# Hymba block: state-space scan, windowed attention, branch mixing and feed-forward

A Trainium2 kernel in Tile, and a series of changes to it. Each change is traced through the code, then its result is given.

The kernel normalises the input, projects it to `U` and to key, value and query heads, and runs a chunked state-space scan beside windowed attention. Both branches are then projected into the residual tiles `x`, and a feed-forward part follows. The projections to `U`, to the heads and into `x` use `mm3`, which sums three products of operands split into high and low float32r parts. SBUF tiles share one-slot tags such as A0 to A12, so a tile gets its slot only when the earlier tile of that tag has no reader left, and data dependencies are tracked by the scheduler. Between `pst.enter_context(pe.pin(True))` and `pst.close()`, pinned PE instructions are also chained one behind another by `tc.issue_after(self.last)`, and the transposes there rotate over the banks that `abank` hands out.

## The inputs

The reference program's inputs, by name, type and shape:

~~~text
x: float32 [1, 1024, 1024]
c: float32 [1, 1024]
w_mod: float32 [1, 1024, 6144]
b_mod: float32 [1, 6144]
norm1_w: float32 [1, 1024]
w_in: float32 [1, 1024, 1280]
lam_re: float32 [1, 32, 64]
lam_im: float32 [1, 32, 64]
log_dt: float32 [1, 32]
ssm_b_re: float32 [1, 32, 64, 16]
ssm_b_im: float32 [1, 32, 64, 16]
ssm_c_re: float32 [1, 32, 16, 64]
ssm_c_im: float32 [1, 32, 16, 64]
ssm_d: float32 [1, 512]
w_glu: float32 [1, 512, 512]
b_glu: float32 [1, 512]
q_norm_w: float32 [1, 64]
k_norm_w: float32 [1, 64]
rel_bias: float32 [32, 8]
sinks: float32 [1, 8]
out_norm_ssm: float32 [1, 512]
out_norm_attn: float32 [1, 512]
w_out: float32 [1, 1024, 1024]
norm2_w: float32 [1, 1024]
w_up: float32 [1, 1024, 5632]
conv_w: float32 [1, 3, 5632]
conv_b: float32 [1, 5632]
w_down: float32 [1, 2816, 1024]
~~~

## The kernel

This version passes the check below. Parts that the changes do not touch are left out, as marked.

~~~python
import itertools
import math
from contextlib import ExitStack, contextmanager
import concourse.bass as bass
import concourse.tile as tile
from concourse import mybir
from concourse._compat import with_exitstack
F32 = mybir.dt.float32
F32R = mybir.dt.float32r
I32 = mybir.dt.int32
AF = mybir.ActivationFunctionType
ALU = mybir.AluOpType
ADD, SUB, MUL, MAX, MIN = ALU.add, ALU.subtract, ALU.mult, ALU.max, ALU.min
L = 1024
D = 1024
NG, NP, NH = 32, 64, 16
T = 8
NC_ = L // T
DH = 64
FFT = 22
VW = 383
SMALL = {}
_off = 0
for _n, _w in (
    ("lam_re", 32), ("lam_im", 32), ("log_dt", 32), ("sgn", 1), ("nsgn", 1), ("neg", 1), ("eps", 1), ("sink", 8),
    ("b_mod", 48), ("n1w", 8), ("n2w", 8), ("b_glu", 4), ("conv_w", 132), ("conv_b", 44),
    ("ons", 4), ("ona", 4), ("qw", 1), ("kw", 1), ("dskip", 8), ("eye16", 16), ("mod16", 16),
):
    SMALL[_n] = (_off, _w)
    _off += _w
NSMALL = _off
PICK = {
    "EI": "a", "EK": "a", "EP": "aaaaaaaav", "ET": "a", "EU": "avaaavaa", "EV": "a", "EW": "a",
    "EZ": "a", "NS0": "a", "NS1": "aav", "PM": "pppvppppp", "QH": "a", "ZH": "a", "YB": "67566556",
}
MOD_AT = (12, 14, 15, 13, 10, 12, 14, 12, 14, 10, 13, 15, 15, 15, 15, 12)
def pick(name, i):
    return PICK[name][i % len(PICK[name])]
LN2 = math.log(2.0)
LN2_HI = 0.693359375
LN2_LO = LN2 - LN2_HI
MAGIC = 12582912.0
TP1 = 6.28125
TP2 = 0.0019350051879882812
TP3 = 2.0 * math.pi - TP1 - TP2
HP1 = 1.5703125
HP2 = math.pi / 2 - HP1
PI_LO = 3.1415925
@with_exitstack
def hymba_kernel(ctx, tc, xT, c, wmod, wu, wkvq, small, consts, relb, pq, wglu, wout, wup, wdn, out):
    nc = tc.nc
    pool = ctx.enter_context(tc.tile_pool(name="sb", bufs=1))
    pp = ctx.enter_context(tc.tile_pool(name="ps", bufs=1, space=bass.MemoryType.PSUM))
    dp = ctx.enter_context(tc.tile_pool(name="dr", bufs=1, space=bass.MemoryType.DRAM))
    bank = [pp.tile([128, 512], F32, name=f"bk{i}") for i in range(8)]
    SIZES = {"HA": 2048, "HB": 2048, "S16": 4128, "XQ": 4096}
    def new(tag, dt=F32):
        return pool.tile([128, SIZES.get(tag, 1024)], dt, tag=tag, name="t" + tag)
    class RT:
        def __init__(self, ap):
            self.r = ap
            self.f = ap.bitcast(F32)
        def __getitem__(self, key):
            return RT(self.r[key])
    def newr(tag):
        return RT(new(tag, F32R))
    vec, act, pol, sync = nc.vector, nc.scalar, nc.gpsimd, nc.sync
    class PE:
        def __init__(self):
            self.pinned, self.last = False, None
        def issue(self, f, a, k):
            if not self.pinned:
                return f(*a, **k)
            with (tc.issue_after(self.last) if self.last is not None else ExitStack()):
                i = f(*a, **k)
            self.last = i.ins
            return i
        def matmul(self, *a, **k):
            return self.issue(nc.tensor.matmul, a, k)
        def transpose(self, *a, **k):
            return self.issue(nc.tensor.transpose, a, k)
        @contextmanager
        def pin(self, on):
            was, self.pinned = self.pinned, on
            yield
            self.pinned = was
    pe = PE()
    def tt(eng, o, a, b, op):
        return eng.tensor_tensor(out=o, in0=a, in1=b, op=op)
    def ts(o, a, s1, op0, s2=None, op1=None):
        if s2 is None:
            vec.tensor_scalar(out=o, in0=a, scalar1=s1, scalar2=None, op0=op0)
        else:
            vec.tensor_scalar(out=o, in0=a, scalar1=s1, scalar2=s2, op0=op0, op1=op1)
    def stt(o, a, s, b, op0, op1):
        return vec.scalar_tensor_tensor(out=o, in0=a, scalar=s, in1=b, op0=op0, op1=op1)
    ENG = {"v": vec, "p": pol, "a": act}
    def cpy(e, o, i):
        if e == "a":
            act.copy(o, i)
        else:
            ENG[e].tensor_copy(out=o, in_=i)
    def split(x, src, hi_eng="a", lo_eng="v"):
        hi, lo = x
        cpy(hi_eng, hi.r, src)
        tt(ENG[lo_eng], lo.r, src, hi.f, SUB)
    def mm3(o, a, b, start, stop, chain=False):
        pe.matmul(o, a[0].r, b[0].r, start=start, stop=False, skip_group_check=chain)
        pe.matmul(o, a[0].r, b[1].r, start=False, stop=False, skip_group_check=chain)
        pe.matmul(o, a[1].r, b[0].r, start=False, stop=stop, skip_group_check=chain)
    def sl(x, cols):
        return x[0][:, cols], x[1][:, cols]
    def gh(ap):
        return ap.rearrange("p (g h) -> p g h", h=16)
    def half(t):
        return t[:, 0:512], t[:, 512:1024]
    sm = pool.tile([128, NSMALL], F32, name="sm")
    sync.dma_start(out=sm, in_=small)
    def S(name, j=0, n=None):
        o, w = SMALL[name]
        return sm[:, o + j:o + (w if n is None else j + n)]
    cn = pool.tile([128, 384], F32, name="cn")
    ident, ones, bdiag = cn[:, 0:128], cn[:, 128:256], cn[:, 256:384]
    early = new("S16")
    cact = new("X7")
    sync.dma_start(out=cact, in_=c.partition_broadcast(128))
    act.activation(out=cact, in_=cact, func=AF.Silu)
    cad = dp.tile([1024], F32, name="cad")
    sync.dma_start(out=cad, in_=cact[0:1, :])
    mod = pool.tile([128, 48], F32, name="mod")
    mods = pool.tile([128, 16], F32, name="mods")
    def emit_mod(j, st, ca):
        sync.dma_start(out=st, in_=wmod[j])
        vec.tensor_tensor_reduce(
            out=st, in0=st, in1=ca, scale=1.0, scalar=S("b_mod", j, 1), op0=MUL, op1=ADD,
            accum_out=mod[:, j:j + 1],
        )
    eps = S("eps")
    def rsqrt_mean(o, t_, ps, n):
        act.activation(out=o, in_=ps, func=AF.Abs_reciprocal_sqrt, scale=1.0 / n, bias=eps)
        act.activation(out=t_, in_=o, func=AF.Square, scale=math.sqrt(0.5 / n))
        stt(t_, ps, n * 1e-6, t_, ADD, MUL)
        return stt(o, t_, -1.5, o, ADD, MUL)
    ab, na = [0], [3]
    def abank():
        ab[0] = (ab[0] + 1) % na[0]
        return bank[4 + ab[0]]
    sb_ = [0]
    def sbank():
        sb_[0] = (sb_[0] + 1) % 3
        return bank[5 + sb_[0]]
    mb = [0]
    def mbank():
        mb[0] = (mb[0] + 1) % 4
        return bank[mb[0]]
    evc = {}
    def evac(o, i, key):
        evc[key] = evc.get(key, -1) + 1
        cpy(pick("E" + key, evc[key]), o, i)
    def xtiles():
        xq = new("XQ")
        return [xq[:, k * 1024:(k + 1) * 1024] for k in range(4)] + [new(f"X{k}") for k in range(4, 8)]
    Bu = pool.tile([128, 32], F32, name="Bu")
    n1s = pool.tile([128, 8], F32, name="n1s")
    ts(n1s, S("n1w"), -1.0, MUL)
    hT, wus = [], []
    for k in range(8):
        if k < 2:
            t_ = newr(("HA", "HB")[k])
            hT.append((t_[:, 0:1024], t_[:, 1024:2048]))
        else:
            hT.append((newr(f"H{2 * k}"), newr(f"H{2 * k + 1}")))
    wux = newr("XQ")
    jt = new("A12")[:, 0:512]
    xs = [new("X4"), new("X5"), new("X6"), early[:, 3072:4096]]
    wst = None
    for k in range(8):
        xk = xs[k % 4]
        sync.dma_start(out=xk, in_=xT[k])
        emit_mod(8 + k, early[:, (k % 3) * 1024:(k % 3 + 1) * 1024], cact)
        if k % 2 == 0:
            wst = new(("W0", "A10")[k // 2 % 2])
# ... lines 183 to 185 left out
        split(w, wst[:, (k % 2) * 512:(k % 2) * 512 + 512])
        stt(mods[:, k:k + 1], mod[:, 8 + k:9 + k], 1.0, n1s[:, k:k + 1], ADD, MUL)
        hi, lo = hT[k]
        act.activation(out=hi.r, in_=xk, func=AF.Identity, scale=mods[:, k:k + 1])
        stt(lo.r, xk, mods[:, k:k + 1], hi.f, MUL, SUB)
        sq = new(("A11", "A1")[k % 2])
        act.activation(out=sq, in_=xk, func=AF.Square)
        if k == 0:
            sync.dma_start(out=cn, in_=consts[:, 0:384])
        for h in range(2):
            pe.matmul(bank[6 + h], ones, sq[:, h * 512:h * 512 + 512], start=(k == 0), stop=(k == 7))
        if k == 1:
            Q12, P12, Bs_t = new("W1"), new("U5"), new("U4")
            sync.dma_start(out=Q12, in_=pq[0])
            sync.dma_start(out=P12, in_=pq[1])
        for j in range(6):
            mm3(bank[j], sl(hT[k], slice(j, 1024, T)), w, k == 0, k == 7)
    rstd = new("X6")
    rc = pool.tile([128, 8], F32, name="rc")
    rtmp = new("A11")
    for h in range(2):
        hs = slice(h * 512, h * 512 + 512)
        normed1 = rsqrt_mean(rstd[:, hs], rtmp[:, hs], bank[6 + h], D).ins
    for j in range(T):
        pe.matmul(bank[7][:, j:j + 1], rstd[0:1, j:1024:T], ones[0:1, 0:1], start=True, stop=True)
    act.copy(rc, bank[7][:, 0:8])
    U = new("S16")[:, 0:4096]
    Uv = U.rearrange("p (g d h) -> p g d h", d=8, h=16)
    def u_out(j, b):
        if pick("EU", j) == "a":
            act.activation(out=Uv[:, :, 7 - j, :], in_=gh(b), func=AF.Identity, scale=rc[:, j:j + 1])
        else:
            ts(Uv[:, :, 7 - j, :], gh(b), rc[:, j:j + 1], MUL)
    for j in range(6):
        u_out(j, bank[j])
    for j, b in ((6, bank[6]), (7, bank[0])):
        for k in range(8):
            mm3(b, sl(hT[k], slice(j, 1024, T)), wus[k], k == 0, k == 7)
        u_out(j, b)
    mst = [new("X4"), new("X5"), new("A4")]
    with tc.issue_after(normed1):
        for k in range(8):
            emit_mod(k, mst[k % 3], cact)
    shs = pool.tile([128, 16], F32R, name="shs")
    shr = RT(shs.rearrange("p (k s) -> p k s", s=2))
    act.copy(shr.r[:, :, 0], mod[:, 0:8])
    tt(vec, shr.r[:, :, 1], mod[:, 0:8], shr.f[:, :, 0], SUB)
    def shift_u():
        b = mbank()
        for k in range(8):
            s_ = [shs[:, 2 * k + i:2 * k + i + 1].to_broadcast([128, 128]) for i in range(2)]
            pe.matmul(b, s_[0], wus[k][0].r, start=(k == 0), stop=False)
            pe.matmul(b, s_[0], wus[k][1].r, start=False, stop=False)
            pe.matmul(b, s_[1], wus[k][0].r, start=False, stop=(k == 7))
        tmp = new("A9")[:, 0:512]
        tt(vec, gh(tmp), gh(b), S("mod16").rearrange("p (o h) -> p o h", o=1).to_broadcast([128, 32, 16]), MUL)
        vec.tensor_reduce(out=Bu, in_=gh(tmp), axis=mybir.AxisListType.X, op=ADD)
    Q1, Q2 = Q12[:, 0:512], Q12[:, 512:1024]
    P1, P2 = P12[:, 0:512], P12[:, 512:1024]
    Bbt = pool.tile([128, 528], F32, name="Bbt")
    vec.memset(Bbt[:, 512:528], 0.0)
    Bb, Bsw, s5 = Bbt[:, 0:512], Bs_t[:, 0:512], Bs_t[:, 512:1024]
    V = [s5[:, i * 32:(i + 1) * 32] for i in range(12)]
    pwt = s5[:, 384:512]
    PWr = pool.tile([128, 288], F32, name="PWr").rearrange("p (g d) -> p g d", d=9)
    PWi = pool.tile([128, 288], F32, name="PWi").rearrange("p (g d) -> p g d", d=9)
    def dexp(o, x_, n_, r, p):
        ts(n_, x_, 1.0 / LN2, MUL, MAGIC, ADD)
        ts(n_, n_, -MAGIC, ADD)
        stt(r, n_, -LN2_HI, x_, MUL, ADD)
        stt(r, n_, -LN2_LO, r, MUL, ADD)
        ts(p, r, 1.0 / 5040.0, MUL)
        for q in (720.0, 120.0, 24.0, 6.0, 2.0, 1.0):
            stt(p, p, 1.0 / q, r, ADD, MUL)
        ts(n_, n_, 127.0, MIN, -127.0, MAX)
        ts(n_, n_, 127.0, ADD, 8388608.0, MUL)
        vec.tensor_copy(out=r.bitcast(I32), in_=n_)
        stt(o, p, 1.0, r, ADD, MUL)
    lr, dt, mag, th, sn, cs = V[0:6]
    ts(lr, S("lam_re"), -1e-4, MIN)
# ... lines 266 to 270 left out
    def trig(o, quarter):
        n_, r = V[6], V[7]
        if quarter:
            ts(n_, th, 1.0 / (2 * math.pi), MUL, 0.25, ADD)
            ts(n_, n_, MAGIC, ADD)
        else:
            ts(n_, th, 1.0 / (2 * math.pi), MUL, MAGIC, ADD)
        ts(n_, n_, -MAGIC, ADD)
        stt(r, n_, -TP1, th, MUL, ADD)
        if quarter:
            ts(r, r, HP1, ADD)
        stt(r, n_, -TP2, r, MUL, ADD)
        if quarter:
            ts(r, r, HP2, ADD)
        stt(r, n_, -TP3, r, MUL, ADD)
        ts(r, r, PI_LO, MIN, -PI_LO, MAX)
        act.activation(out=o, in_=r, func=AF.Sin)
    trig(sn, False)
    trig(cs, True)
# ... lines 290 to 308 left out
    def cpow(dst, n, src, by):
        o = pwt[:, 0:32 * n].rearrange("p (g d) -> p g d", d=n)
        xr, xi = PWr[:, :, src:src + n], PWi[:, :, src:src + n]
        yr = PWr[:, :, by:by + 1].to_broadcast([128, 32, n])
        yi = PWi[:, :, by:by + 1].to_broadcast([128, 32, n])
        dr, di = PWr[:, :, dst:dst + n], PWi[:, :, dst:dst + n]
        tt(vec, dr, xr, yr, MUL)
        tt(vec, o, xi, yi, MUL)
        tt(vec, dr, dr, o, SUB)
        tt(vec, di, xr, yi, MUL)
        tt(vec, o, xi, yr, MUL)
        tt(vec, di, di, o, ADD)
# ... lines 321 to 323 left out
    def bg(v):
        return v.rearrange("p (g o) -> p g o", o=1).to_broadcast([128, 32, 16])
    f2, t2 = V[0], V[1]
    ts(t0, fi, S("nsgn"), MUL)
    ts(f2, fr, S("nsgn"), MUL)
    ts(t2, fi, -1.0, MUL)
    tt(vec, gh(Bb), gh(Q1), bg(fr), MUL)
    tt(vec, gh(jt), gh(Q2), bg(t0), MUL)
    tt(vec, Bb, Bb, jt, ADD)
    tt(vec, gh(Bsw), gh(Q2), bg(f2), MUL)
    tt(vec, gh(jt), gh(Q1), bg(t2), MUL)
    tt(vec, Bsw, Bsw, jt, ADD)
    act.activation(out=P1, in_=P1, func=AF.Identity, scale=S("sgn"))
    act.activation(out=P2, in_=P2, func=AF.Identity, scale=S("neg"))
    def outer(eng, o, tmp, g0, ng, nd, u, v):
        o = o.rearrange("p (g d h) -> p g d h", d=nd, h=16)
        tmp = tmp.rearrange("p (g d h) -> p g d h", d=nd, h=16)
        shp = [128, ng, nd, 16]
        def bx(w_):
            return gh(w_)[:, g0:g0 + ng, :].rearrange("p g (o h) -> p g o h", o=1).to_broadcast(shp)
        def by(w_):
            return w_[:, g0:g0 + ng, 0:nd].rearrange("p g (d o) -> p g d o", o=1).to_broadcast(shp)
        tt(eng, o, bx(u), by(PWr), MUL)
        tt(eng, tmp, bx(v), by(PWi), MUL)
        return tt(eng, o, o, tmp, ADD).ins
    IB = [new(f"A{5 + i}") for i in range(4)]
    hp = ctx.enter_context(ExitStack())
    hp.enter_context(tc.high_priority(0))
    for i in range(4):
        tmp = new("A10") if i == 3 else IB[i + 1]
        with tc.issue_after(normed1):
            built = outer(vec, IB[i], tmp, 8 * i, 8, 8, Bb, Bsw)
    hp.close()
    sA, sB = new("X4"), new("X5")
    scr = [(sA[:, 0:512], sB[:, 0:512]), (sA[:, 512:1024], sB[:, 512:1024])]
    kq = pool.tile([128, 1], F32, name="kq")
    stt(kq, S("qw"), 0.125, S("kw"), MUL, MUL)
    kk = newr("XQ")
    KH, KL = [kk[:, 0:1024], kk[:, 1024:2048]], [kk[:, 2048:3072], kk[:, 3072:4096]]
    vtok = new("A11")
    qx = new("X7")
    qn = []
    bcol = pool.tile([128, 6], F32, name="bcol")
    brow = pool.tile([2, 128 * 2], F32, name="brow")
    def head_w(t):
        wst = new("W0")
        sync.dma_start(out=wst, in_=wkvq[t])
        w = (newr(f"U{2 * (t % 2)}"), newr(f"U{2 * (t % 2) + 1}"))
        split(w, wst)
# ... lines 373 to 379 left out
        vec.tensor_copy(out=r, in_=b[0:2, 0:128])
        with pe.pin(False):
            pe.matmul(b2[:, 0:1], r, ones[0:2, 0:1], start=True, stop=True)
        vec.tensor_copy(out=bcol[:, t:t + 1], in_=b2[:, 0:1])
        return w
    def head_mm(b, w, k, hs):
        mm3(b, sl(w, slice(k * 128, k * 128 + 128)), sl(hT[k], hs), k == 0, k == 7)
    def head_out(t, h, b):
        hs = slice(h * 512, h * 512 + 512)
        dst = (qx if t < 2 else qn[t - 2])[:, hs]
        bc = bcol[:, t:t + 1]
        tt(vec, dst, b, rstd[:, hs], MUL)
        if t == 1:
            act.activation(out=dst, in_=dst, func=AF.Identity, bias=bc)
            b2 = abank()
            for q in range(4):
                pe.transpose(b2[:, q * 128:(q + 1) * 128], dst[:, q * 128:(q + 1) * 128], ident)
            evac(vtok[:, hs], b2, "V")
            return
        sq, rs = scr[h]
        act.activation(out=sq, in_=dst, func=AF.Square, bias=bc)
        b2 = abank()
        pe.matmul(b2, bdiag, sq, start=True, stop=True)
        rsqrt_mean(rs, sq, b2, DH)
        stt(dst, dst, bc, rs, ADD, MUL)
        if t == 0:
            ts(dst, dst, kq, MUL)
            for kv in range(2):
                p0, p1 = slice(kv * 64, kv * 64 + 64), slice(64 - kv * 64, 128 - kv * 64)
                kh, kl = KH[kv][:, hs], KL[kv][:, hs]
                act.copy(kh.r[p0, :], dst[p0, :])
                act.copy(kh.r[p1, :], dst[p0, :])
# ... lines 412 to 414 left out
    def head(t):
        w = head_w(t)
        yield
        for h in range(2):
            b = mbank()
            for k in range(8):
                head_mm(b, w, k, halves[h])
                if k == 7:
                    with pe.pin(False):
                        head_out(t, h, b)
                yield
    pst = ExitStack()
    pst.enter_context(pe.pin(True))
    shift_u()
    h0 = itertools.chain(*[head(t) for t in range(4)])
    next(h0)
    WJt = [new(f"A{9 + i}") for i in range(4)]
    def emit_wj(i):
        b = abank()
        for q in range(4):
            g = 4 * i + q
            pe.transpose(b[:, q * 128:(q + 1) * 128], IB[g // 8][:, (g % 8) * 128:(g % 8 + 1) * 128], ident)
        evac(WJt[i // 2][:, (i % 2) * 512:(i % 2 + 1) * 512], b, "W")
    UTt = [None] * 4
    def emit_ut(i):
        if i % 2 == 0:
            UTt[i // 2] = new(f"A{i // 2}")
        b = abank()
        for q in range(4):
            g = 4 * i + q
            pe.transpose(b[:, q * 128:(q + 1) * 128], U[:, g * 128:(g + 1) * 128], ident)
        for q in range(4):
            g = 4 * i + q
            act.activation(out=UTt[i // 2][:, (g % 8) * 128:(g % 8 + 1) * 128], in_=b[:, q * 128:(q + 1) * 128], func=AF.Identity, bias=Bu[:, g:g + 1])
    for i in range(8):
        emit_ut(i)
        if i == 3:
            next(h0)
    for i in range(8):
        emit_wj(i)
    def UT(g):
        return UTt[g // 8][:, (g % 8) * 128:(g % 8 + 1) * 128]
    def WJ(g):
        return WJt[g // 8][:, (g % 8) * 128:(g % 8 + 1) * 128]
    scan = new("S16")
    SR = scan[:, 0:2064].rearrange("p (g c) -> p g c", c=129)
    SI = scan[:, 2064:4128].rearrange("p (g c) -> p g c", c=129)
    for i in range(4):
        br_, bi_ = abank(), abank()
        for q in range(4):
            for par in range(2):
                g = 2 * (4 * i + q) + par
                ps = slice(par * 64, par * 64 + 64)
                pe.matmul(br_[ps, q * 128:(q + 1) * 128], WJ(g)[:, 0:64], UT(g), start=True, stop=True)
                pe.matmul(bi_[ps, q * 128:(q + 1) * 128], WJ(g)[:, 64:128], UT(g), start=True, stop=True)
        if i:
            next(h0)
        evac(SR[:, 4 * i:4 * i + 4, 1:129], br_.rearrange("p (g c) -> p g c", c=128), "I")
        if i != 1:
            next(h0)
        evac(SI[:, 4 * i:4 * i + 4, 1:129], bi_.rearrange("p (g c) -> p g c", c=128), "I")
    vec.memset(SR[:, :, 0:1], 0.0)
    vec.memset(SI[:, :, 0:1], 0.0)
    pst.close()
    CAt = [new(f"A{i}") for i in (5, 6, 7, 8, 4)]
    later = ExitStack()
    later.enter_context(tc.issue_after(built))
    for i in range(4):
        outer(vec, CAt[i][:, 0:1008], CAt[i + 1][:, 0:1008], 7 * i, 7, 9, P1, P2)
    for q in range(2):
        outer(vec, CAt[4][:, q * 288:(q + 1) * 288], CAt[4][:, 600:888], 28 + 2 * q, 2, 9, P1, P2)
    later.close()
    def CA(g):
        return CAt[g // 7][:, (g % 7) * 144:(g % 7 + 1) * 144]
    em, mid = new("A9"), new("A10")
    rb = em[0:32, 128:136]
    mask = em[:, 256:384]
    vd = dp.tile([8, 128 * VW], F32, name="vd")
    vdv = vd.rearrange("h (p v) -> p h v", v=VW)
    sync.dma_start(out=em[0:32, 0:128], in_=consts[0:32, 384:512])
    sync.dma_start(out=rb, in_=relb)
    pol.memset(mask, -1e30)
    kd = dp.tile([16, 32, 240], F32, name="kd")
    kz = em[0:16, 512:624]
    pol.memset(kz, 0.0)
    sync.dma_start(out=kd[:, :, 0:112], in_=kz.rearrange("p (o x) -> p o x", o=1).to_broadcast([16, 32, 112]))
    rbk = [abank(), abank()]
    for h in range(8):
        pe.matmul(rbk[h // 4][:, (h % 4) * 128:(h % 4 + 1) * 128], rb[:, h:h + 1].to_broadcast([32, 128]),
                  em[0:32, 0:128], start=True, stop=True)
    for j in range(2):
        act.copy(mid[:, j * 512:(j + 1) * 512], rbk[j])
    mk = mask.rearrange("p (o v) -> p o v", o=1)
    sync.dma_start(out=vdv[:, :, 0:128], in_=mk.to_broadcast([128, 8, 128]))
    sync.dma_start(out=vdv[:, :, 256:VW], in_=mk[:, :, 0:127].to_broadcast([128, 8, 127]))
    sync.dma_start(out=vdv[:, :, 128:256], in_=mid.rearrange("p (h v) -> p h v", h=8))
    ka = new("A12")
    kav = ka.rearrange("p (i d h) -> p i d h", d=8, h=16)
    for i2 in range(2):
        b = abank()
        for i1 in range(4):
            for q in range(4):
                g = 8 * q + 4 * i2 + i1
                pe.matmul(b[32 * q:32 * q + 32, i1 * 128:(i1 + 1) * 128], Bbt[:, g * 16:g * 16 + 32], CA(g)[:, 0:128],
                          start=True, stop=True, tile_position=(0, 32 * q))
        evac(ka[:, i2 * 512:(i2 + 1) * 512], b, "K")
    ddv = pool.tile([128, 128], F32, name="ddt").rearrange("p (i h) -> p i h", h=16)
    tt(vec, ddv, S("dskip").rearrange("p (i o) -> p i o", o=1).to_broadcast([128, 8, 16]),
       S("eye16").rearrange("p (o h) -> p o h", o=1).to_broadcast([128, 8, 16]), MUL)
    tt(vec, kav[:, :, 0, :], kav[:, :, 0, :], ddv, ADD)
    for q in range(4):
        sync.dma_start(out=kd[:, 8 * q:8 * q + 8, 112:240],
                       in_=ka[32 * q:32 * q + 16, :].rearrange("p (g x) -> p g x", x=128))
    Tb = [new("A9").rearrange("p (h j) -> p h j", h=4), new("A10").rearrange("p (h j) -> p h j", h=4)]
    for kv in range(2):
        flat = vd[4 * kv:4 * kv + 4, 127:127 + 128 * (VW - 1)]
        sync.dma_start(out=Tb[kv], in_=flat.rearrange("h (p v) -> p h v", v=VW - 1)[:, :, 0:256])
    with pe.pin(True):
        for _ in range(17):
            next(h0, None)
    for _ in h0:
        pass
    last = [(t, w, h, mbank()) for t, w in [(t, head_w(t)) for t in (4, 5)] for h in range(2)]
# ... lines 538 to 542 left out
    ep = pool.tile([128, 14 * 16], F32, name="ep")
# ... lines 544 to 556 left out
    def cmac(l, dst, src, n):
        step = max(1, 512 // n)
        for g0 in range(0, 16, step):
            g1 = min(16, g0 + step)
            shp = [128, g1 - g0, n]
            tp = bank[7][:, 0:(g1 - g0) * n].rearrange("p (g c) -> p g c", c=n)
            e_r = er[l][:, g0:g1].rearrange("p (g o) -> p g o", o=1).to_broadcast(shp)
# ... lines 564 to 577 left out
    QS = {}
# ... lines 579 to 593 left out
    def WI(g):
        return WIt[g // 16][:, (g % 16) * 128:(g % 16 + 1) * 128]
# ... lines 596 to 642 left out
    bw = pool.tile([128, 8], F32, name="bw")
# ... lines 644 to 647 left out
    bg2 = pool.tile([128, 4], F32, name="bg2")
    ts(bg2, S("b_glu"), 0.5, MUL)
    for h in range(2):
# ... lines 651 to 667 left out
        for n in range(4):
            src = zT[n][:, hs]
            stt(src, src, bw[:, n:n + 1], rss, MUL, MUL)
            mx[n, h] = half(newr(f"A{n + 4 * h}"))
            split(mx[n, h], src)
    def branch_norm(h):
        src = [yT[h][i // 2][:, i % 2, :] for i in range(4)]
        tg_ = (("U4", "U5"), ("H4", "H5"))[h]
        (acc, sq), (rs, yt) = half(new(tg_[0])), half(new(tg_[1]))
        act.activation(out=acc, in_=src[0], func=AF.Square)
        for m in range(1, 4):
            act.activation(out=sq, in_=src[m], func=AF.Square)
            tt(vec, acc, acc, sq, ADD)
        b = bank[(7, 0)[h]]
        pe.matmul(b, ones, acc, start=True, stop=True)
        rsqrt_mean(rs, yt, b, 512)
        for m in range(4):
            yo = (yt, sq)[m % 2]
            stt(yo, src[m], bw[:, 4 + m:5 + m], rs, MUL, MUL)
            mx[4 + m, h] = half(newr(f"H{8 + 4 * h + m}"))
            split(mx[4 + m, h], yo)
    hp = ctx.enter_context(ExitStack())
    hp.enter_context(tc.high_priority(0))
    yT = [[new(f"U{2 * h + j}").rearrange("p (i t) -> p i t", i=2) for j in range(2)] for h in range(2)]
    att = pool.tile([128, 16 * 20], F32, name="att")
    for n in range(8):
        av = bank[2]
        for kv in range(2):
            u = 2 * n + kv
            w_ = 256 if n else 128
            k0 = (n - 1) * 128 if n else 0
            P = new(("H4", "H5", "A12")[u % 3])[:, 0:4 * w_].rearrange("p (i j) -> p i j", i=4)
            PT = new(("H6", "H7")[u % 2])
            m_, ng, su, es, rd = [att[:, 20 * u + 4 * z:20 * u + 4 * z + 4] for z in range(5)]
            for i2 in range(2):
                b = bank[i2]
                for i1 in range(2):
                    o = b[:, i1 * 256:i1 * 256 + w_]
# ... lines 706 to 708 left out
                for i1 in range(2):
                    i = 2 * i2 + i1
                    vec.tensor_tensor_reduce(
                        out=P[:, i, :], in0=b[:, i1 * 256:i1 * 256 + w_], in1=Tb[kv][:, i, 256 - w_:256],
                        scale=1.0, scalar=S("sink", 4 * kv + i, 1), op0=ADD, op1=MAX, accum_out=m_[:, i:i + 1],
                    )
            ts(ng, m_, -1.0, MUL)
            tt(vec, es, S("sink", 4 * kv, 4), m_, SUB)
            with tc.issue_after(gelus[7]):
                act.activation(out=es, in_=es, func=AF.Exp)
                for i in range(4):
                    act.activation(out=P[:, i, :], in_=P[:, i, :], func=AF.Exp, bias=ng[:, i:i + 1],
                                   accum_out=su[:, i:i + 1])
            tt(vec, rd, su, es, ADD)
            unit.append(vec.reciprocal(out=rd, in_=rd).ins)
            tt(ENG[pick("PM", u)], P, P, rd.rearrange("p (i o) -> p i o", o=1).to_broadcast([128, 4, w_]), MUL)
            nb = w_ // 128
            for kb in range(nb):
                b = bank[3 + kb]
                for i in range(4):
                    pe.transpose(b[:, i * 128:(i + 1) * 128], P[:, i, kb * 128:kb * 128 + 128], ident)
                evac(PT[:, kb * 512:kb * 512 + 512], b, "P")
            for kb in range(nb):
                blk = (n - 1 + kb) if n else 0
                pe.matmul(av[kv * 64:kv * 64 + 64, :], vtok[:, blk * 128 + kv * 64:blk * 128 + kv * 64 + 64],
                          PT[:, kb * 512:kb * 512 + 512], start=(kb == 0), stop=(kb == nb - 1))
        for j in range(2):
            evac(yT[n // 4][j][:, :, (n % 4) * 128:(n % 4) * 128 + 128],
                 av[:, 256 * j:256 * j + 256].rearrange("p (i q) -> p i q", i=2), "T")
        if n % 4 == 3:
            branch_norm(n // 4)
    hp.close()
    xq = new("XQ")
    x = [xq[:, k * 1024:(k + 1) * 1024] for k in range(4)] + [new(f"X{k}") for k in range(4, 8)]
    ld = [0]
    slots = [("U0", "U1"), ("U4", "U5"), ("U0", "U1")]
    slots += [(("U4", "U5"), ("U2", "U3"), ("U0", "U1"))[i % 3] for i in range(5)]
    def wload(src):
        i = ld[0]
        ld[0] += 1
        st = new("W0" if i < 4 else f"W{i % 2}")
        sync.dma_start(out=(st if len(src.shape) == 2 else st.rearrange("p (d c) -> p d c", d=2)), in_=src)
        w = (newr(slots[i][0]), newr(slots[i][1]))
        split(w, st)
        return w
    n2s = pool.tile([128, 8], F32, name="n2s")
    ts(n2s, S("n2w"), -1.0, MUL)
    wo2 = wout.rearrange("d p (b c) -> b p d c", b=2)
    def proj(d, h, br_i, b, w):
        for k in range(4):
            mm3(b, sl(w, slice((d % 2) * 512 + k * 128, (d % 2) * 512 + k * 128 + 128)), mx[4 * br_i + k, h], k == 0, k == 3)
        hs = slice(h * 512, h * 512 + 512)
        g1 = mod[:, 16 + d:17 + d]
        if br_i == 0:
            i = act.activation(out=x[d][:, hs], in_=b, func=AF.Identity, scale=g1)
            pol.dma_start(out=x[d][:, hs], in_=xT[d][:, hs], accum_op=ADD)
            return i
        return stt(x[d][:, hs], b, g1, x[d][:, hs], MUL, ADD)
    ma = new("S16")
    cact3 = ma[:, 0:1024]
    sync.dma_start(out=cact3, in_=cad.partition_broadcast(128))
    mst = [ma[:, 1024 * i:1024 * i + 1024] for i in (1, 2, 3)]
    order = (4, 5, 6, 7, 0, 1, 2, 3)
    wS = {}
    for i, d in enumerate(order):
        if i % 2 == 0:
            st = new("W0")
            sync.dma_start(out=st.rearrange("p (d c) -> p d c", d=2), in_=wo2[0, :, d:d + 2])
            t_ = newr(("HA", "HB")[(i // 2 + 1) % 2])
            w = (t_[:, 0:1024], t_[:, 1024:2048])
            split(w, st)
        wS[d] = w
        for h in range(2 if d > 3 else 1):
            proj(d, h, 0, bank[5 + h], w)
        for q in (2 * i, 2 * i + 1):
            with tc.issue_after(unit[MOD_AT[q]]):
                emit_mod(24 + q, mst[q % 3], cact3)
    for k in range(8):
        stt(mods[:, 8 + k:9 + k], mod[:, 32 + k:33 + k], 1.0, n2s[:, k:k + 1], ADD, MUL)
    ht, A = {}, {}
    def spots(*tags):
        out_ = []
        for tag in tags:
            t_ = newr(tag)
            out_ += [half(t_[:, i:i + 1024]) for i in range(0, min(4096, SIZES.get(tag, 1024)), 1024)]
        return out_
    def normed(k, h, rs):
        t_ = ht[k, h]
        stt(t_, x[k][:, h * 512:h * 512 + 512], mods[:, 8 + k:9 + k], rs, MUL, MUL)
        act.activation(out=t_, in_=t_, func=AF.Identity, bias=mod[:, 24 + k:25 + k])
    def operand(i, k, v):
        split(A[i][k], v, "a", "v")
# ... lines 801 to 804 left out
    def raw(f, which):
        i = ri[0]
        ri[0] += 1
        t_ = new(raws[i] if i < LEADS else (("X4", "W0"), ("X5", "W1"))[which][f % 2])
        sync.dma_start(out=t_, in_=wup[f + FFT * which])
        wraw[f, which] = half(t_)
    def weight(f, i):
        i_ = wi_[0]
# ... lines 813 to 821 left out
        if i not in (1, 2) and (f, 1) not in wraw:
            raw(f, 1)
        g1, g2 = wraw.get((f, 1), (None, None))
        if i == 5:
            tt(vec, v1, v1, g1, SUB)
            tt(vec, g1, g1, g2, ADD)
        elif i == 6:
            tt(vec, g1, g2, v1, SUB)
        elif i == 3:
            tt(vec, g1, v2, g1, SUB)
        split(w, {1: v1, 2: v2, 3: g1, 4: g2, 5: g1, 6: g1, 7: v1}[i], "a", "p" if i in (1, 2, 4) else "v")
    free = [5, 6, 7, 0, 1, 2, 3, 4]
    M = {}
    CHAIN = {6: 1, 7: 1, 4: 1, 3: 5}
    def product(f, i):
        M[f, i] = M[f, CHAIN[i]] if i in CHAIN else free.pop(0)
        b = bank[M[f, i]]
        for k in range(4):
            mm3(b, sl(wp[f, i], slice(k * 128, k * 128 + 128)), A[i][k], k == 0 and i not in CHAIN, k == 3, i in CHAIN)
    xd = [dp.tile([128, 1024], F32, name=f"xd{d}") for d in range(8)]
    gd = [dp.tile([128, 1024], F32, name=f"gd{f}") for f in range(FFT)]
# ... lines 843 to 859 left out
    def rms(h):
        acc, sq = accs[h]
        pe.matmul(bank[4], ones, acc, start=True, stop=True)
        rsqrt_mean(sq, acc, bank[4], D)
        tags = ("H4", "H5", "H6", "H7") if h else ("A0", "A1", "A2", "A3")
        for k, t_ in enumerate([q for tag in tags for q in half(new(tag))]):
            ht[k, h] = t_
        return sq
# ... lines 868 to 946 left out
    cw = S("conv_w")
    def conv(t_, tl, src):
        act.activation(out=t_, in_=src, func=AF.Identity, scale=cw[:, 88 + tl:89 + tl], bias=S("conv_b", tl, 1))
        for lag in (1, 2):
            o = 44 * (2 - lag) + tl
            stt(t_[:, lag:1024], src[:, 0:1024 - lag], cw[:, o:o + 1], t_[:, lag:1024], MUL, ADD)
# ... lines 953 to 957 left out
    DEST = {1: (0, 0), 2: (0, 0), 3: (1, 0), 6: (1, 0), 5: (1, 1), 7: (1, 1), 4: (0, 1)}
    G, W = {}, {}
    def fetch(p):
        ts_ = [t_[:, i:i + 1024] for tag in homes[p] for t_ in (new(tag),) for i in range(0, min(4096, SIZES.get(tag, 1024)), 1024)]
        for j in range(2):
            sync.dma_start(out=ts_[j], in_=gd[2 * p + j])
            sync.dma_start(out=ts_[2 + j], in_=wdn[2 * p + j])
            for h in range(2):
                G[p, h, j] = ts_[j][:, h * 512:h * 512 + 512]
                W[p, j, h] = ts_[2 + j][:, h * 512:h * 512 + 512]
    def mixed(v):
        r_ = half(newr(SLOTS[cn_["slot"] % len(SLOTS)]))
        cn_["slot"] += 1
        split(r_, v, "a", "vvp"[cn_["split"] % 3])
        cn_["split"] += 1
        return r_
    SLOTS = ("U0", "U1", "U4", "U5", "U2", "U3", "A8", "H7", "H6")
# ... lines 975 to 996 left out
    def mix_next():
        if len(ready) < len(steps):
            c_, i, p = steps[len(ready)]
            ready.append(operands(i, p))
# ... lines 1001 to 1019 left out
    AHEAD = 7
# ... lines 1021 to 1053 left out
    XL = {21: (0, 1, 2, 3), 30: (4, 5, 6, 7)}
    XP = {24: 0, 25: 1, 26: 2, 27: 3, 33: 4, 34: 5, 35: 6, 36: 7}
    xt, pend, touched, banks = {}, None, set(), {}
    np_ = 0
    AH = 3
# ... lines 1059 to 1092 left out
def _layout(inp):
# ... lines 1094 to 1097 left out
    def kt(w, cols):
        return w[:, cols].reshape(8, 128, len(cols)).transpose(1, 0, 2).reshape(128, 8 * len(cols))
# ... lines 1100 to 1106 left out
    def cols(v, n):
        return v.reshape(n, 128).T
    sm = np.zeros((128, NSMALL), f)
    def put(name, a):
        o, w = SMALL[name]
        sm[:a.shape[0], o:o + w] = a
# ... lines 1113 to 1135 left out
    put("mod16", np.tile(np.eye(16, dtype=f), (8, 1)))
    put("eye16", np.tile(np.eye(32, 16, dtype=f), (4, 1)))
# ... lines 1138 to 1168 left out
def kernel(**inputs):
# ... lines 1170 to 1176 left out
    for i, a in enumerate(_layout(inputs)):
        arrays[f"in_{i}_dram"] = a
        args.append(nc.dram_tensor(f"in_{i}_dram", a.shape, _mybir.dt.from_np(a.dtype), kind="ExternalInput").ap())
    args.append(nc.dram_tensor("out_0_dram", (8, 128, 1024), _mybir.dt.float32, kind="ExternalOutput").ap())
# ... lines 1181 to 1185 left out
~~~

## The check

Each version is built for the chip and then run in the instruction-level simulator with its race detector on. The run must end, and the outputs must be finite and agree with the reference within bounds. A version can fail by a data race (a PSUM bank conflict among them), a semaphore race, a deadlock, NaN or inf, wrong values, a read of memory that it has not written, or a refusal by the build. The simulator fills memory that was never written with NaN and refuses most reads of bytes that still belong to an earlier tile. Tile gives a tile its slot at its first write; tiles of one tag take their slots in the order in which the code first writes them, while other ready work may be reordered; a deadlock over slots is found when the kernel is built.

## Change 1, to the kernel above

~~~diff
--- before.py
+++ after.py
@@ -140,7 +140,7 @@
         act.activation(out=o, in_=ps, func=AF.Abs_reciprocal_sqrt, scale=1.0 / n, bias=eps)
         act.activation(out=t_, in_=o, func=AF.Square, scale=math.sqrt(0.5 / n))
         stt(t_, ps, n * 1e-6, t_, ADD, MUL)
-        return stt(o, t_, -1.5, o, ADD, MUL)
+        stt(o, t_, -1.5, o, ADD, MUL)
     ab, na = [0], [3]
     def abank():
         ab[0] = (ab[0] + 1) % na[0]
@@ -205,7 +205,7 @@
     rtmp = new("A11")
     for h in range(2):
         hs = slice(h * 512, h * 512 + 512)
-        normed1 = rsqrt_mean(rstd[:, hs], rtmp[:, hs], bank[6 + h], D).ins
+        rsqrt_mean(rstd[:, hs], rtmp[:, hs], bank[6 + h], D)
     for j in range(T):
         pe.matmul(bank[7][:, j:j + 1], rstd[0:1, j:1024:T], ones[0:1, 0:1], start=True, stop=True)
     act.copy(rc, bank[7][:, 0:8])
@@ -222,10 +222,9 @@
         for k in range(8):
             mm3(b, sl(hT[k], slice(j, 1024, T)), wus[k], k == 0, k == 7)
         u_out(j, b)
-    mst = [new("X4"), new("X5"), new("A4")]
-    with tc.issue_after(normed1):
-        for k in range(8):
-            emit_mod(k, mst[k % 3], cact)
+    mst = [new("X4"), new("X5"), new("A9")]
+    for k in range(8):
+        emit_mod(k, mst[k % 3], cact)
     shs = pool.tile([128, 16], F32R, name="shs")
     shr = RT(shs.rearrange("p (k s) -> p k s", s=2))
     act.copy(shr.r[:, :, 0], mod[:, 0:8])
@@ -237,7 +236,7 @@
             pe.matmul(b, s_[0], wus[k][0].r, start=(k == 0), stop=False)
             pe.matmul(b, s_[0], wus[k][1].r, start=False, stop=False)
             pe.matmul(b, s_[1], wus[k][0].r, start=False, stop=(k == 7))
-        tmp = new("A9")[:, 0:512]
+        tmp = new("A11")[:, 0:512]
         tt(vec, gh(tmp), gh(b), S("mod16").rearrange("p (o h) -> p o h", o=1).to_broadcast([128, 32, 16]), MUL)
         vec.tensor_reduce(out=Bu, in_=gh(tmp), axis=mybir.AxisListType.X, op=ADD)
     Q1, Q2 = Q12[:, 0:512], Q12[:, 512:1024]
@@ -345,15 +344,21 @@
             return w_[:, g0:g0 + ng, 0:nd].rearrange("p g (d o) -> p g d o", o=1).to_broadcast(shp)
         tt(eng, o, bx(u), by(PWr), MUL)
         tt(eng, tmp, bx(v), by(PWi), MUL)
-        return tt(eng, o, o, tmp, ADD).ins
+        tt(eng, o, o, tmp, ADD)
     IB = [new(f"A{5 + i}") for i in range(4)]
     hp = ctx.enter_context(ExitStack())
     hp.enter_context(tc.high_priority(0))
     for i in range(4):
         tmp = new("A10") if i == 3 else IB[i + 1]
-        with tc.issue_after(normed1):
-            built = outer(vec, IB[i], tmp, 8 * i, 8, 8, Bb, Bsw)
+        outer(vec, IB[i], tmp, 8 * i, 8, 8, Bb, Bsw)
     hp.close()
+    CAt = [new(f"A{i}") for i in range(5)]
+    for i in range(4):
+        outer(vec, CAt[i][:, 0:1008], CAt[i + 1][:, 0:1008], 7 * i, 7, 9, P1, P2)
+    for q in range(2):
+        outer(vec, CAt[4][:, q * 288:(q + 1) * 288], CAt[4][:, 600:888], 28 + 2 * q, 2, 9, P1, P2)
+    def CA(g):
+        return CAt[g // 7][:, (g % 7) * 144:(g % 7 + 1) * 144]
     sA, sB = new("X4"), new("X5")
     scr = [(sA[:, 0:512], sB[:, 0:512]), (sA[:, 512:1024], sB[:, 512:1024])]
     kq = pool.tile([128, 1], F32, name="kq")
@@ -438,7 +443,7 @@
     UTt = [None] * 4
     def emit_ut(i):
         if i % 2 == 0:
-            UTt[i // 2] = new(f"A{i // 2}")
+            UTt[i // 2] = new(f"A{5 + i // 2}")
         b = abank()
         for q in range(4):
             g = 4 * i + q
@@ -446,12 +451,11 @@
         for q in range(4):
             g = 4 * i + q
             act.activation(out=UTt[i // 2][:, (g % 8) * 128:(g % 8 + 1) * 128], in_=b[:, q * 128:(q + 1) * 128], func=AF.Identity, bias=Bu[:, g:g + 1])
-    for i in range(8):
-        emit_ut(i)
-        if i == 3:
-            next(h0)
-    for i in range(8):
-        emit_wj(i)
+    for i0, n_ in ((0, 4), (4, 2), (6, 2)):
+        for i in range(i0, i0 + n_):
+            emit_wj(i)
+        for i in range(i0, i0 + n_):
+            emit_ut(i)
     def UT(g):
         return UTt[g // 8][:, (g % 8) * 128:(g % 8 + 1) * 128]
     def WJ(g):
@@ -467,8 +471,7 @@
                 ps = slice(par * 64, par * 64 + 64)
                 pe.matmul(br_[ps, q * 128:(q + 1) * 128], WJ(g)[:, 0:64], UT(g), start=True, stop=True)
                 pe.matmul(bi_[ps, q * 128:(q + 1) * 128], WJ(g)[:, 64:128], UT(g), start=True, stop=True)
-        if i:
-            next(h0)
+        next(h0)
         evac(SR[:, 4 * i:4 * i + 4, 1:129], br_.rearrange("p (g c) -> p g c", c=128), "I")
         if i != 1:
             next(h0)
@@ -476,16 +479,6 @@
     vec.memset(SR[:, :, 0:1], 0.0)
     vec.memset(SI[:, :, 0:1], 0.0)
     pst.close()
-    CAt = [new(f"A{i}") for i in (5, 6, 7, 8, 4)]
-    later = ExitStack()
-    later.enter_context(tc.issue_after(built))
-    for i in range(4):
-        outer(vec, CAt[i][:, 0:1008], CAt[i + 1][:, 0:1008], 7 * i, 7, 9, P1, P2)
-    for q in range(2):
-        outer(vec, CAt[4][:, q * 288:(q + 1) * 288], CAt[4][:, 600:888], 28 + 2 * q, 2, 9, P1, P2)
-    later.close()
-    def CA(g):
-        return CAt[g // 7][:, (g % 7) * 144:(g % 7 + 1) * 144]
     em, mid = new("A9"), new("A10")
     rb = em[0:32, 128:136]
     mask = em[:, 256:384]
~~~

The change builds `CAt` early in tags A0 to A4, puts `UTt` on A5 to A8, interleaves `emit_wj` with `emit_ut`, moves `mst[2]` and the `shift_u` scratch to A9 and A11, and drops the `normed1` and `built` edges. Two things are to be checked: whether every `IB` tile is fully read before `UTt` takes its slot, and whether A0 to A4 are free for `CAt` from its first write to its last read.

`emit_wj(i)` transposes `IB[g // 8]` for `g = 4 * i + q`. Calls 0 to 3 read `IB[0]` and `IB[1]`, calls 4 and 5 read `IB[2]`, and calls 6 and 7 read `IB[3]`. The loop over `((0, 4), (4, 2), (6, 2))` puts them before `emit_ut` 0 to 3, 4 to 5 and 6 to 7, which write A5 and A6, then A7, then A8. The pinned chain keeps that order on the PE, so each `IB` tile has had all eight transposes before its slot is claimed.

`outer` fills `CAt` from `P1`, `P2`, `PWr` and `PWi`. The only earlier printed tile on A0 to A4 is `sq` on A1, read by the `ones` matmuls. `CAt[4]` keeps results in columns 0 to 575 and scratch in 600 to 887. `UTt` and `CAt` share no tag, so neither needs the other's release, and the next printed tiles there are `mx`, far below. On A9 and A11, `mst[2]` and `tmp` are consumed before `WJt` follows. The dropped edges ordered issue only; data dependencies remain tracked.

Verdict: it passes the check.

Result: the version passed the check.

## Change 2, to the kernel above

~~~diff
--- before.py
+++ after.py
@@ -222,7 +222,7 @@
         for k in range(8):
             mm3(b, sl(hT[k], slice(j, 1024, T)), wus[k], k == 0, k == 7)
         u_out(j, b)
-    mst = [new("X4"), new("X5"), new("A4")]
+    mst = [new("X4"), new("X5"), new("A0")]
     with tc.issue_after(normed1):
         for k in range(8):
             emit_mod(k, mst[k % 3], cact)
@@ -438,7 +438,7 @@
     UTt = [None] * 4
     def emit_ut(i):
         if i % 2 == 0:
-            UTt[i // 2] = new(f"A{i // 2}")
+            UTt[i // 2] = new(f"A{5 + i // 2}")
         b = abank()
         for q in range(4):
             g = 4 * i + q
@@ -476,7 +476,7 @@
     vec.memset(SR[:, :, 0:1], 0.0)
     vec.memset(SI[:, :, 0:1], 0.0)
     pst.close()
-    CAt = [new(f"A{i}") for i in (5, 6, 7, 8, 4)]
+    CAt = [new(f"A{i}") for i in range(5)]
     later = ExitStack()
     later.enter_context(tc.issue_after(built))
     for i in range(4):
~~~

The change moves the third `mst` buffer from A4 to A0, `UTt` from A0–A3 to A5–A8, and `CAt` to A0–A4. Two things are to be checked: whether the A0 slot passes from its earlier tile to `mst` and then to `CAt` without a circular wait, and whether `IB` is released by `emit_wj` before `emit_ut` must write A5 to A8 under the pinned PE order.

`mst[2]` is the first printed tile on A0. `emit_mod(2)` and `emit_mod(5)` fill it by DMA and reduce it on VectorE from `cact` and `S("b_mod", j, 1)`, with no pinned PE work among their inputs. `CAt[0]` is first written further down, from `P1`, `P2`, `PWr` and `PWi`, and `UTt` no longer names A0. The slot passes from `mst` to `CAt` in a straight line, with no circle.

`UTt` now lies on A5 to A8, where `IB[0]` to `IB[3]` lie. The loop still makes all eight `emit_ut` calls before any `emit_wj`. The activations of `emit_ut(0)` need A5, which `IB[0]` keeps until `emit_wj(0)` and `emit_wj(1)` have transposed it. The pinned chain puts those behind every `emit_ut` transpose. With `na = [3]` banks, the fourth call, `emit_ut(3)`, needs the bank of `emit_ut(0)`, still unread by its activations. So A5 waits for `emit_wj(0)`, that for `emit_ut(3)`, that for the bank, and the bank for the activations that wait for A5. `emit_ut(2)` is stopped before A6 in the same manner. No schedule can be completed.

Verdict: it deadlocks.

Result: the version deadlocked.

~~~text
DeadlockException: Deadlock detected!
Tile tA5_643 (needed by I-648, InstActivation from kernel.py::448) is waiting for a slot of tag 'A5' of pool 'sb' (bufs=1); all of that tag's slots are held by tA5_561.
Tile tS16_754 (needed by I-845, InstMemset from kernel.py::476) is waiting for a slot of tag 'S16' of pool 'sb' (bufs=1); all of that tag's slots are held by tS16_382.
Tile tA6_660 (needed by I-665, InstActivation from kernel.py::448) is waiting for a slot of tag 'A6' of pool 'sb' (bufs=1); all of that tag's slots are held by tA6_562.
Tile tW0_1176 (needed by I-1177, InstDMACopy from kernel.py::370) is waiting for a slot of tag 'W0' of pool 'sb' (bufs=1); all of that tag's slots are held by tW0_1086.
[cut]
~~~

## Change 3, on top of change 1

~~~diff
--- before.py
+++ after.py
@@ -752,10 +752,6 @@
             mm3(b, sl(w, slice((d % 2) * 512 + k * 128, (d % 2) * 512 + k * 128 + 128)), mx[4 * br_i + k, h], k == 0, k == 3)
         hs = slice(h * 512, h * 512 + 512)
         g1 = mod[:, 16 + d:17 + d]
-        if br_i == 0:
-            i = act.activation(out=x[d][:, hs], in_=b, func=AF.Identity, scale=g1)
-            pol.dma_start(out=x[d][:, hs], in_=xT[d][:, hs], accum_op=ADD)
-            return i
         return stt(x[d][:, hs], b, g1, x[d][:, hs], MUL, ADD)
     ma = new("S16")
     cact3 = ma[:, 0:1024]
~~~

The change removes the `br_i == 0` branch of `proj`, so both branches go through the `stt` that multiplies by `g1` and adds `x[d]`. Two things are to be checked: whether `x[d][:, hs]` holds `xT` before the first `stt` reads it, and whether the XQ and X4 to X7 slots pass to `x` only after the last readers of their earlier tiles.

`x` consists of four slices of a new XQ tile and new tiles on X4 to X7. In the version it starts from, the activation filled `x[d][:, hs]` and `pol.dma_start` added `xT[d]`; both stood in the removed branch. What is left is `stt(x[d][:, hs], b, g1, x[d][:, hs], MUL, ADD)`, which takes `x[d][:, hs]` as its addend. `order` begins with 4, so the first call is `proj(4, 0, 0, bank[5], w)` on `x[4]`, the X4 tile. No line between the list `x` and that call writes it or loads `xT`.

The printed earlier users of XQ and X4 to X7, such as `kk`, `scr`, `rstd` and `qx`, stand above `hp.close()`, and a slot passes on only after its readers finish. That handover is in order, but it writes nothing. The `stt` is both the first write, which takes X4, and a read of the same columns, so it meets bytes that still belong to the earlier X4 tile. The simulator refuses the read. A chip would add those stale bytes in place of `xT` and lose the residual.

Verdict: it reads memory that it has not written, or goes out of bounds.

Result: the version read memory that it had not written, or went out of bounds.

~~~text
RuntimeError: Attempt to read data for sbuf tensor tX4_2658 (id: 222) accessed memory that's potentially conflicting with
  - tX4_1770 (line 58, id: 136)
~~~
